# A change to a kernel

A Trainium2 kernel in Tile. Each change is traced through the code before it is run; then its result is given, and at the end why.

## The inputs

From the reference program:

~~~python
D_MODEL = 2048
BATCH = 1
SEQ = 256
DEPTH = 1
DEC_BATCH = 8
DEC_SEQ = 8
PAST_LEN = 2048
PAGE_SIZE = 128
D_CONV = D_MODEL // 2
D_SSM = D_MODEL - D_CONV
CONV_WIDTH = 31
SSM_GROUP_CH = 16
N_SSM_GROUPS = D_SSM // SSM_GROUP_CH
SSM_STATE = 64
D_FF = ((8 * D_MODEL // 3 + 255) // 256) * 256
D_IN = 2 * D_CONV + D_SSM
EPS = 1e-6
DT_MIN = 1e-3
DT_MAX = 1e-1
kernel_name = "hymba_conformer_conv_s5_decode_step"
_first_inputs = setup_inputs
_narrow_inputs = setup_inputs
~~~

The reference program's inputs, by name, type and shape:

~~~text
x_prompt: float32 [1, 256, 2048]
x_sample: float32 [8, 8, 2048]
state_conv: float32 [1, 8, 30, 1024]
state_ssm_re: float32 [1, 8, 64, 64]
state_ssm_im: float32 [1, 8, 64, 64]
norm_mix: float32 [1, 2048]
w_in: float32 [1, 2048, 3072]
conv_w: float32 [1, 31, 1024]
conv_b: float32 [1, 1024]
conv_ln_g: float32 [1, 1024]
conv_ln_b: float32 [1, 1024]
ssm_A_re: float32 [1, 64, 64]
ssm_A_im: float32 [1, 64, 64]
ssm_log_dt: float32 [1, 64]
ssm_B_re: float32 [1, 64, 64, 16]
ssm_B_im: float32 [1, 64, 64, 16]
ssm_C_re: float32 [1, 64, 16, 64]
ssm_C_im: float32 [1, 64, 16, 64]
ssm_D: float32 [1, 1024]
w_glu: float32 [1, 1024, 1024]
gnorm_conv: float32 [1, 1024]
gnorm_ssm: float32 [1, 1024]
w_out: float32 [1, 2048, 2048]
norm_ffn: float32 [1, 2048]
w_ffn_gate: float32 [1, 2048, 5632]
w_ffn_up: float32 [1, 2048, 5632]
w_ffn_down: float32 [1, 5632, 2048]
norm_final: float32 [2048]
~~~

## The kernel

This version passes the check below. Parts that the changes do not touch are left out, as marked.

~~~python
import math
from contextlib import ExitStack, contextmanager
import concourse.bass as bass
import concourse.tile as tile
from concourse import mybir
from concourse._compat import with_exitstack
F32 = mybir.dt.float32
F32R = mybir.dt.float32r
I32 = mybir.dt.int32
AF = mybir.ActivationFunctionType
OP = mybir.AluOpType
PSUM = bass.MemoryType.PSUM
DRAM = bass.MemoryType.DRAM
NTOK = 320
EPS = 1e-6
MAGIC = 12582912.0
BASE = 1000000
ORDER = (("s", 0), ("s", 1), ("c", 0), ("c", 1), ("c", 2), ("c", 3))
S0, S1 = (8 * ORDER.index(("s", i)) + 8 for i in range(2))
E_AT = {3: ("bbe", 1024), 6: ("convy", 0), 7: ("convy", 1024)}
PT_BUFS = 2
N_CBLK = 1
P_POST = 32
PLAN = ([(w, b, 3 + b, 4 + 1.2 * i + d) for i, b in enumerate((0, 1, 3, 6, 7))
         for w, d in (("v", 0), ("pre", 0.6))]
        + [x for b in range(4) for x in (("e", b, S0, S0 + 2 + b),)
           + ((("v", (2, 4, 5)[b], S0, S0 + 2 + b), ("pre", (2, 4, 5)[b], S0, S0 + 2.6 + b))
              if b < 3 else ())]
        + [("scan", 0, S0, S0 + 6)]
        + [("w", b, S0, S0 + 4 + b) for b in range(2)]
        + [("e", b, S1, S1 + 2 + b - 4) for b in range(4, 8)]
        + [("scan", 1, S1, S1 + 6)]
        + [x for b in range(8) for x in (("post", b, S1, P_POST + 1.5 * b),)
           + ((("w", b + 2, S1, P_POST - 2 + 1.5 * b),) if b < 6 else ())])
J_LN = 13
P_RMIX = 0.58
S_COPY = 65
P_LN = 62
SEQ = ("glu", "ssm", "conv")
P_GELU = 29
P_STATES = 4.37
S_CONV = [24, 24, 32, 32, 40, 40, 48, 48]
A_CONV = [25, 26, 33, 34, 41, 42, 49, 50]
P_CONV = [29, 31, 38, 40, 50, 53, 57, 60]
DMA_AHEAD = 9
RAW_BUFS = 4
ET = 2
VW = 2
N_UBUF = 2
UW = 656
PREP_AHEAD = 2
@with_exitstack
def kernel_body(ctx: ExitStack, tc: tile.TileContext,
                       x_prompt, x_sample, state_conv, state_ssm_re, state_ssm_im,
                       norm_mix, w_in, conv_w, conv_b, conv_ln_g, conv_ln_b,
                       ssm_A_re, ssm_A_im, ssm_log_dt, ssm_B_re, ssm_B_im, ssm_C_re, ssm_C_im,
                       ssm_D, w_glu, gnorm_conv, gnorm_ssm, w_out, norm_ffn, w_ffn_gate,
                       w_ffn_up, w_ffn_down, norm_final,
                       y_prompt, y_sample, ncv_p, nre_p, nim_p, ncv_s, nre_s, nim_s):
    nc = tc.nc
    V, A, G, T, SP = nc.vector, nc.scalar, nc.gpsimd, nc.tensor, nc.sync
    SLOT = 1000
    @contextmanager
    def when(slot):
        old = tc.cur_priority
        tc.cur_priority = int(BASE + slot * SLOT)
        yield
        tc.cur_priority = old
    const = ctx.enter_context(tc.tile_pool(name="const", bufs=1))
    rawp = ctx.enter_context(tc.tile_pool(name="rawp", bufs=RAW_BUFS))
    hlp = ctx.enter_context(tc.tile_pool(name="hlp", bufs=3))
    bigp = ctx.enter_context(tc.tile_pool(name="bigp", bufs=1))
    tmp = ctx.enter_context(tc.tile_pool(name="tmp", bufs=4))
    dram = ctx.enter_context(tc.tile_pool(name="dram", bufs=1, space=DRAM))
    psm = ctx.enter_context(tc.tile_pool(name="psm", bufs=5, space=PSUM))
    pss = ctx.enter_context(tc.tile_pool(name="pss", bufs=2, space=PSUM))
    def mm_tile():
        return psm.tile([128, NTOK], F32, tag="mm", name="mm")
    def sx_tile(shape):
        return pss.tile(shape, F32, tag="sx", name="sx")
    def cx_tile(shape):
        return pss.tile(shape, F32, tag="cx", name="cx", bufs=1)
    class Group:
        def __init__(self, srcs, nk, rhs, done):
            self.srcs, self.nk, self.rhs, self.done = srcs, nk, rhs, done
# ... lines 86 to 89 left out
    def add_group(*a, **kw):
        g = Group(*a, **kw)
        groups.append(g)
        for k0 in range(0, g.nk, 2):
            subs.append((g, k0))
    def emit_dma(i):
        g, k0 = subs[i]
        r = rawp.tile([128, 2, 512], F32, tag="raw", name="raw")
        for w, row0, col0, n, off in g.srcs:
            SP.dma_start(r[:, :, off:off + n],
                         w[row0 + k0 * 128:row0 + (k0 + 2) * 128, col0:col0 + n]
                         .rearrange("(k p) n -> p k n", p=128))
        raws[i] = r
    def emit_prep(i):
        g, k0 = subs[i]
        src = raws.pop(i)
        hi = hlp.tile([128, 2, 512], F32R, tag="hi", name="hi")
        lo = hlp.tile([128, 2, 512], F32R, tag="lo", name="lo")
        A.activation(hi, src, AF.Copy)
        V.tensor_tensor(lo, src, hi.bitcast(F32), op=OP.subtract)
        hls[i] = (hi, lo)
# ... lines 111 to 135 left out
    ident = const.tile([128, 128], F32, name="ident")
    ii = tmp.tile([128, 128], I32, tag="t", name="ii")
    G.iota(ii, pattern=[[1, 128]], base=0, channel_multiplier=-1)
    V.tensor_scalar(ident, ii, 0.0, None, op0=OP.is_equal)
    dmask = const.tile([128, 16], F32, name="dmask")
    im = tmp.tile([128, 16], I32, tag="t", name="im")
    G.iota(im, pattern=[[-1, 16]], base=0, channel_multiplier=1)
    V.tensor_scalar(dmask, im, 112.0, None, op0=OP.is_equal)
    ones1k = const.tile([128, 128], F32, name="ones1k")
    V.memset(ones1k, 1.0 / 1024.0)
    big = bigp.tile([128, 2, 16, NTOK], F32R, tag="big40", name="xhl")
    xh, xl = big[:, 0], big[:, 1]
    xTd = dram.tile([128, 16, NTOK], F32, name="xTd")
    tok = [(0, 128, x_prompt[0, 0:128, :]), (128, 128, x_prompt[0, 128:256, :]),
           (256, 64, x_sample.rearrange("b t d -> (b t) d"))]
    def r_tile(name):
        return const.tile([128, NTOK], F32, name=name, tag="R", bufs=2)
# ... lines 153 to 155 left out
    PV = const.tile([128, 72], F32, name="PV")
    convw = const.tile([128, 8, 32], F32, name="convw")
    G.memset(convw[:, :, 31:32], 0.0)
    def pv(i):
        return PV[:, i:i + 1]
    NMIX, NFFN, CB, LNG, LNB, GNC, GNS = 0, 16, 32, 40, 48, 56, 64
    cpool = ctx.enter_context(ExitStack())
    convp = cpool.enter_context(tc.tile_pool(name="convp", bufs=1))
    spool = ctx.enter_context(ExitStack())
    s5 = spool.enter_context(tc.tile_pool(name="s5", bufs=1))
    convy = convp.tile([128, 8, NTOK], F32, name="convy")
    def sm_tile(shape, name):
        return s5.tile(shape, F32, name=name, tag="sm", bufs=4)
    late = {}
    pvn = tmp.tile([56, 128], F32, tag="t", name="pvn")
    dummy = const.tile([1, 2], F32, name="dummy")
# ... lines 172 to 174 left out
    xearly = bigp.tile([128, 3, 1536], F32, tag="h20", name="xearly")
# ... lines 176 to 179 left out
    def load_x(cb):
        c0, n = xcols[cb]
        if c0 < 1536:
            t = xearly.rearrange("p b c -> p (b c)")[:, 3 * c0:3 * (c0 + n)]
        else:
            t = convp.tile([128, 1536], F32, name="xb", tag="wide")
        t = t.rearrange("p (j c) -> p j c", j=3)
        SP.dma_start(t[:, 0:2, :], xpv[:, :, c0:c0 + n])
        SP.dma_start(t[:64, 2, :], xsv[:, c0:c0 + n])
        xview[cb] = t
    nmn = tmp.tile([16, 128], F32, tag="t", name="nmn")
    def load_params():
        r0 = 0
        for src, n in pv_rows[1:]:
            SP.dma_start(pvn[r0:r0 + n], src.rearrange("l (r c) -> (l r) c", c=128))
            r0 += n
        late["cwn"] = s5.tile([128, 1024], F32, tag="ww", name="cwn", bufs=VW)
        SP.dma_start(late["cwn"][:31], conv_w[0])
    ssq = const.tile([128, 3, 5], F32, name="ssq")
    V.memset(ssq, 1.0)
    warm = sx_tile([128, 128])
    def x_block(cb):
        c0, w = xcols[cb]
        t = xview[cb]
        for kk in range(w // 128):
            k = c0 // 128 + kk
            with when(k / 2 - 2):
                ps = (cx_tile if k % 3 == 2 else sx_tile)([128, NTOK])
                for j, (t0, n, _) in enumerate(tok):
                    T.transpose(ps[:, t0:t0 + n], t[:n, j, kk * 128:(kk + 1) * 128], ident[:n, :n])
                if k == 0:
                    p = sx_tile([128, 16])
                    T.transpose(p, nmn, ident[:16, :16])
                    V.tensor_copy(PV[:, 0:16], p)
                A.activation(xh[:, k, :], ps, AF.Copy, scale=pv(NMIX + k))
                V.scalar_tensor_tensor(xl[:, k, :], ps, pv(NMIX + k), xh[:, k, :].bitcast(F32),
                                       op0=OP.mult, op1=OP.subtract)
                xr = convy[:, k % 8, :]
                nc.any.tensor_copy(xr, ps)
            with when(k):
                SP.dma_start(xTd[:, k, :], xr)
        with when(2):
            for j, (t0, n, _) in enumerate(tok):
                scr = s5.tile([128, 512], F32, name="sqx", tag="t2", bufs=1)
                A.activation(scr[:n, :w], t[:n, j, :], AF.Square, accum_out=ssq[:n, j, cb:cb + 1])
    def channel_vectors():
        with when(13):
            p = sx_tile([128, 56])
            T.transpose(p, pvn, ident[:56, :56])
            V.tensor_copy(PV[:, 16:72], p)
            for h in range(2):
                ps = sx_tile([128, 4, 31])
                for c in range(4):
                    T.transpose(ps[:, c, :], late["cwn"][:31, (4 * h + c) * 128:(4 * h + c + 1) * 128],
                                ident[:31, :31])
                V.tensor_copy(convw[:, 4 * h:4 * h + 4, 0:31], ps)
    def newton_rsqrt(dst, v, t):
        V.tensor_scalar(dst.bitcast(I32), v.bitcast(I32), -0.5, 1597463007.0,
                        op0=OP.mult, op1=OP.add)
        for _ in range(4):
            V.tensor_tensor(t, dst, dst, op=OP.mult)
            V.scalar_tensor_tensor(t, t, -0.5, v, op0=OP.mult, op1=OP.mult)
            V.scalar_tensor_tensor(dst, t, 1.5, dst, op0=OP.add, op1=OP.mult)
    def rstd_bcast(dst, v):
        g, t = (tmp.tile([128, 3], F32, name=n, tag="rt", bufs=4) for n in ("rg", "rt"))
        newton_rsqrt(g, v, t)
        ps = sx_tile([128, NTOK])
        for j, (t0, n, _) in enumerate(tok):
            T.matmul(ps[:, t0:t0 + n], g[:n, j:j + 1].to_broadcast([n, 128]), ident[:n, :n],
                     start=True, stop=True)
        V.tensor_copy(dst, ps)
    def token_mean(src, n_ch):
        ps = sx_tile([128, 3])
        for j, (t0, n, _) in enumerate(tok):
            T.matmul(ps[:n, j:j + 1], src[:, t0:t0 + n], ones1k[:, 0:1], start=True, stop=True)
        v = tmp.tile([128, 3], F32, name="rv", tag="rt", bufs=4)
        V.memset(v[64:128, 2:3], 1.0)
        V.tensor_scalar(v[:, 0:2], ps[:, 0:2], 1024.0 / n_ch, EPS, op0=OP.mult, op1=OP.add)
        V.tensor_scalar(v[:64, 2:3], ps[:64, 2:3], 1024.0 / n_ch, EPS, op0=OP.mult, op1=OP.add)
        return v
    def x_rstd():
        v = tmp.tile([128, 3], F32, name="rv", tag="rt", bufs=4)
        V.reduce_sum(v, ssq, axis=mybir.AxisListType.X)
        V.tensor_scalar(v, v, 1.0 / 2048.0, EPS, op0=OP.mult, op1=OP.add)
        rstd_bcast(Rmix, v)
    ubufs = [convp.tile([128, UW], F32, name=f"ubuf{i}") for i in range(N_UBUF)]
# ... lines 266 to 268 left out
    ysum = convp.tile([128, NTOK], F32, name="ysum")
    sc_dram = state_conv[0].rearrange("b t c -> (b t) c")
    us_ = {}
    tapw = convp.tile([128, 8, 4, 8], F32, name="tapw")
    tapd = dram.tile([1024, 32], F32, name="tapd")
    blkmask = const.tile([128, 32], F32, name="blkmask")
    def conv_taps():
        bi = tmp.tile([128, 32], I32, tag="t", name="bi")
        G.iota(bi, pattern=[[-4, 32]], base=0, channel_multiplier=1)
        bf = tmp.tile([128, 32], F32, tag="t", name="bf")
        V.tensor_copy(bf, bi)
        V.scalar_tensor_tensor(bf, bf, -3.0, bf, op0=OP.add, op1=OP.mult)
        V.tensor_scalar(blkmask, bf, 0.0, None, op0=OP.is_le)
        SP.dma_start(tapd.rearrange("(n p) k -> p n k", p=128), convw)
        SP.dma_start(tapw, bass.AP(tensor=tapd.tensor, offset=tapd.offset,
                                   ap=[[8, 128], [4096, 8], [1024, 4], [1, 8]]))
    cw_ = {}
    def conv_weights(c):
        w = convp.tile([128, 4, 8, 32], F32, name="cw", bufs=1)
        V.tensor_tensor(w, tapw[:, c, :, :, None].to_broadcast([128, 4, 8, 32]),
                        blkmask[:, None, None, :].to_broadcast([128, 4, 8, 32]), op=OP.mult)
        cw_[c] = w
    def conv_chunk(c):
        u = us_.pop(c)
        traced.add(("conv", c))
        stn = convp.tile([120, 2, 128], F32, name="stn", bufs=1)
        SP.dma_start(stn, sc_dram[:, c * 128:(c + 1) * 128]
                     .rearrange("(h r) c -> r h c", h=2))
        win_ = u[:, 350:654].rearrange("p (b t) -> p b t", t=38)
        A.activation(win_[:, :, 30:38], u[:, 286:350].rearrange("p (b t) -> p b t", t=8), AF.Copy)
        pc = sx_tile([128, 368])
        ps = pc[:, 0:240].rearrange("p (h r) -> p h r", h=2)
        for h in range(2):
            T.transpose(ps[:, h, :], stn[:, h, :], ident[:120, :120])
        A.activation(win_[:, :, 0:30], ps.rearrange("p h (b t) -> p (h b) t", t=30), AF.Copy)
        ps = pc[:94, 240:368]
        T.transpose(ps, u[:, 256:350], ident)
        uo = convp.tile([94, 128], F32, name="uo", bufs=1)
        A.activation(uo, ps, AF.Copy)
        SP.dma_start(ncv_p[0, 0, :, c * 128:(c + 1) * 128], uo[0:30])
        SP.dma_start(ncv_s[0, :, 22:30, c * 128:(c + 1) * 128], uo[30:94])
        ub = convp.tile([128, 4, UW - 24], F32, name="ub", tag="wide")
        for b in range(4):
            SP.dma_start(ub[:, b, :],
                         bass.AP(tensor=u.tensor, offset=u[32 * b:32 * b + 32].offset,
                                 ap=[[u.ap[0][0], 32], [8, 4], [1, UW - 24]]))
        cw = cw_.pop(c)
        with when(P_CONV[c]):
            acc = cx_tile([128, NTOK])
            for k in range(8):
                for b in range(4):
                    T.matmul(acc[32 * b:32 * b + 32, 0:256], cw[:, b, k, :], ub[:, b, k:k + 256],
                             start=(k == 0), stop=False, skip_group_check=True)
            for k in range(8):
                for b in range(4):
                    T.matmul(acc[32 * b:32 * b + 32, 256:320].rearrange("p (b t) -> p b t", t=8),
                             cw[:, b, k, :],
                             bass.AP(tensor=ub.tensor, offset=ub[:, b, 350 + k:351 + k].offset,
                                     ap=[list(ub.ap[0]), [38, 8], [1, 8]]),
                             start=False, stop=(k == 7), skip_group_check=True)
            A.activation(convy[:, c, :], acc, AF.Identity, bias=pv(CB + c))
        if c == 0:
            V.tensor_copy(ysum, convy[:, 0, :])
        else:
            V.tensor_tensor(ysum, ysum, convy[:, c, :], op=OP.add)
    us = bigp.tile([128, 5248], F32, tag="h20", name="us")
    uall = us[:, 0:2624].rearrange("p (g j) -> p g j", g=64)
    S = us[:, 2624:5248].rearrange("p (r q j) -> p r q j", r=2, q=32)
    st0 = S[:, :, :, 33:41]
    ud = dram.tile([8, 8, 128, 41], F32, name="ud")
    yd = dram.tile([1024, NTOK], F32, name="yd")
    KTd = dram.tile([8, 15, 16, 128], F32, name="KTd")
    pw = s5.tile([128, 9, 2, 32], F32, name="pw")
    CT = s5.tile([128, 2, 32, 16], F32, name="CT")
    Sn = s5.tile([128, 2, 32, 8], F32, name="Sn")
    hbd = s5.tile([128, 4, 2, 2, 41], F32, name="hbd")
    s_in = s5.tile([128, 4, 8, 41], F32, name="s_in")
    APr = s5.tile([128, 6, 32], F32, name="APr")
    APi = s5.tile([128, 6, 2, 32], F32, name="APi")
    Cblk = [s5.tile([128, 4, 2, 2, 16], F32, name=f"cblk{i}") for i in range(N_CBLK)]
    def cmul(eng, outr, outi, ar, ai, br, bi, t1, t2):
        eng.tensor_tensor(outr, ar, br, op=OP.mult)
        eng.tensor_tensor(t1, ai, bi, op=OP.mult)
        eng.tensor_tensor(outi, ar, bi, op=OP.mult)
        eng.tensor_tensor(t2, ai, br, op=OP.mult)
        eng.tensor_tensor(outr, outr, t1, op=OP.subtract)
        eng.tensor_tensor(outi, outi, t2, op=OP.add)
    def vexp(out, v, t, p_, ki):
        V.tensor_scalar(v, v, -87.0, 88.0, op0=OP.max, op1=OP.min)
        V.tensor_scalar(t, v, 1.4426950408889634, MAGIC, op0=OP.mult, op1=OP.add)
        V.tensor_scalar(t, t, MAGIC, None, op0=OP.subtract)
        V.scalar_tensor_tensor(v, t, -0.693359375, v, op0=OP.mult, op1=OP.add)
        V.scalar_tensor_tensor(v, t, 2.12194440e-4, v, op0=OP.mult, op1=OP.add)
        V.tensor_scalar(ki, t, 127.0, 8388608.0, op0=OP.add, op1=OP.mult)
        V.tensor_scalar(p_, v, 1.0 / 40320.0, None, op0=OP.mult)
        for c in (1.0 / 5040, 1.0 / 720, 1.0 / 120, 1.0 / 24, 1.0 / 6, 0.5, 1.0):
            V.scalar_tensor_tensor(p_, p_, c, v, op0=OP.add, op1=OP.mult)
        V.scalar_tensor_tensor(out, p_, 1.0, ki.bitcast(F32), op0=OP.add, op1=OP.mult)
    an = [sm_tile([32, 128], f"an{i}") for i in range(2)]
    ld = s5.tile([32, 2], F32, name="ld")
    def s5_load():
        SP.dma_start(an[0], ssm_A_re[0].rearrange("(q g) p -> q (g p)", g=2))
        SP.dma_start(an[1], ssm_A_im[0].rearrange("(q g) p -> q (g p)", g=2))
        SP.dma_start(ld, ssm_log_dt[0].rearrange("(q g) -> q g", g=2))
    def s5_load2():
        braw = s5.tile([128, 2, 32, 16], F32, tag="et", name="braw", bufs=ET)
        cn = [s5.tile([128, 8, 64], F32, name=f"cn{i}", tag="et", bufs=ET) for i in range(2)]
# ... lines 376 to 379 left out
        stn = [[sm_tile([128, 128], f"ssn{r}{h}") for h in range(2)] for r in range(2)]
        for r, src in enumerate((state_ssm_re, state_ssm_im)):
            for h in range(2):
                SP.dma_start(stn[r][h], src[0].rearrange("b (q g) p -> b q (g p)", g=2)
# ... lines 384 to 387 left out
    def s5_params():
        dtn = sm_tile([32, 128], "dtn")
        V.tensor_copy(dtn.rearrange("q (g p) -> q g p", g=2),
                      ld[:, :, None].to_broadcast([32, 2, 64]))
        ps = sx_tile([128, 3, 32])
        for i in range(3):
            T.transpose(ps[:, i, :], dtn if i == 2 else an[i], ident[:32, :32])
        prm = s5.tile([128, 1024], F32, name="prm", tag="vw", bufs=VW)
        P = s5p["P"] = prm[:, 0:512].rearrange("p (i q) -> p i q", q=32)
# ... lines 397 to 417 left out
        r2, z2, s2 = P[:, 10:12, :], P[:, 12:14, :], P[:, 14:16, :]
        V.scalar_tensor_tensor(r2[:, 0, :], th, -1.0, th, op0=OP.mult, op1=OP.max)
        V.tensor_scalar(r2[:, 0, :], r2[:, 0, :], -1.0, math.pi / 2, op0=OP.mult, op1=OP.add)
        V.tensor_copy(r2[:, 1, :], th)
# ... lines 422 to 431 left out
        t1, t2 = P[:, 13, :], P[:, 14, :]
# ... lines 433 to 443 left out
        V.tensor_tensor(t2, nr, Ai, op=OP.mult)
        V.tensor_tensor(kim, kim, t2, op=OP.subtract)
# ... lines 446 to 450 left out
        for lo_, n, by in ((4, 2, 6), (0, 4, 4)):
# ... lines 452 to 456 left out
        q8 = s5.tile([128, 6, 2, 32], F32, name="q8", tag="pt1", bufs=PT_BUFS)
        V.tensor_copy(q8[:, 0], pw[:, 0])
        cmul(V, q8[:, 1, 0], q8[:, 1, 1], pw[:, 0, 0], pw[:, 0, 1], pw[:, 0, 0], pw[:, 0, 1],
             w1[:, 0, 0], w1[:, 1, 0])
        b0 = q8[:, 1, 0][:, None, :].to_broadcast([128, 2, 32])
        b1 = q8[:, 1, 1][:, None, :].to_broadcast([128, 2, 32])
        cmul(V, q8[:, 2:4, 0], q8[:, 2:4, 1], q8[:, 0:2, 0], q8[:, 0:2, 1], b0, b1,
             w1[:, 0, :2], w1[:, 1, :2])
        for i in (4, 5):
            p = q8[:, i - 1]
            cmul(V, q8[:, i, 0], q8[:, i, 1], p[:, 0], p[:, 1], p[:, 0], p[:, 1],
                 w1[:, 0, 0], w1[:, 1, 0])
        V.tensor_copy(APr, q8[:, :, 0])
        V.tensor_scalar(APi[:, :, 0], q8[:, :, 1], -1.0, None, op0=OP.mult)
        V.tensor_copy(APi[:, :, 1], q8[:, :, 1])
    def s5_params2():
        kr, kim = s5p["P"][:, 10, :], s5p["P"][:, 11, :]
        z = sm_tile([112, 128], "zr")
        G.memset(z, 0.0)
        for c in Cblk:
            G.memset(c, 0.0)
        G.memset(s_in[:, :, :, 32:33], 0.0)
        G.memset(S[:, :, :, 0:1], 0.0)
        G.memset(hbd, 0.0)
        for b in range(8):
            SP.dma_start(KTd[b, 8:15], z)
        braw, cn, stn = s5_load2()
        krb = kr[:, :, None].to_broadcast([128, 32, 16])
        kib = kim[:, :, None].to_broadcast([128, 32, 16])
        tb = s5.tile([128, 2, 512], F32, name="tb", tag="vw", bufs=VW)
        late["bbe"] = convp.tile([128, 2048], F32, name="bbe", tag="wide")
        Bb = late["Bb"] = late["bbe"][:, 0:1024].rearrange("p (r q c) -> p r q c", r=2, q=32)
        tb0 = tb[:, 0].rearrange("p (q c) -> p q c", q=32)
        tb1 = tb[:, 1].rearrange("p (q c) -> p q c", q=32)
        cmul(V, Bb[:, 0], Bb[:, 1], krb, kib, braw[:, 0], braw[:, 1], tb0, tb1)
        up = s5.tile([64, 2, 32, 16], F32, name="up", tag="ww", bufs=VW)
        for r in range(2):
            for h in range(2):
                ps = sx_tile([64, 4, 128])
                for k in range(4):
                    T.transpose(ps[:, k, :], cn[r][:, 4 * h + k, :], ident)
                for g2, dst in enumerate((CT[:64], up)):
                    A.activation(dst[:, r, 16 * h:16 * h + 16, :]
                                 .rearrange("p (k q) c -> p k q c", k=4),
                                 ps.rearrange("p k (q g c) -> p k q g c", q=4, g=2)[:, :, :, g2, :],
                                 AF.Copy, scale=-1.0 if r else 1.0)
        SP.dma_start(CT[64:128], up)
        for r in range(2):
            ps = sx_tile([128, 2, 128])
            for h in range(2):
                T.transpose(ps[:, h, :], stn[r][h], ident)
            A.activation(st0[:, r].rearrange("p (h q) b -> p h b q", h=2),
                         ps.rearrange("p h (b q) -> p h b q", b=8), AF.Copy)
    Vt, Et, Wt = {}, {}, {}
    def cmul_block(e, o, x, y, shape, op0, op1):
        t = [s5.tile(shape, F32, name="pt1", tag="pt1", bufs=PT_BUFS) for _ in range(2)]
        e.tensor_tensor(o[:, :, 0], x(0), y(0), op=OP.mult)
        e.tensor_tensor(t[0], x(1), y(1), op=OP.mult)
        e.tensor_tensor(o[:, :, 1], x(0), y(1), op=OP.mult)
        e.tensor_tensor(o[:, :, 0], o[:, :, 0], t[0], op=op0)
        e.tensor_tensor(t[1], x(1), y(0), op=OP.mult)
        e.tensor_tensor(o[:, :, 1], o[:, :, 1], t[1], op=op1)
    def pool_v(b):
        v = s5.tile([128, 4, 2, 8, 16], F32, name="vw", tag="vw", bufs=VW)
        Vt[b] = v
        qs, Bb = slice(4 * b, 4 * b + 4), late["Bb"]
        def pb(r):
            return pw[:, 1:9, r, qs].rearrange("p s q -> p q s")[:, :, :, None].to_broadcast([128, 4, 8, 16])
        def bb(r):
            return Bb[:, r, qs, :][:, :, None, :].to_broadcast([128, 4, 8, 16])
        cmul_block(V, v, pb, bb, [128, 4, 8, 16], OP.subtract, OP.add)
    def pool_w(b):
        w = s5.tile([128, 4, 2, 8, 16], F32, name="ww", tag="ww", bufs=VW)
        Wt[b] = w
        qs = slice(4 * b, 4 * b + 4)
        def pb(r):
            return pw[:, 0:8, r, qs].rearrange("p s q -> p q s")[:, :, :, None].to_broadcast([128, 4, 8, 16])
        def cb(r):
            return CT[:, r, qs, :][:, :, None, :].to_broadcast([128, 4, 8, 16])
        cmul_block(V, w, pb, cb, [128, 4, 8, 16], OP.add, OP.subtract)
    def s5_cblk(b):
        cb = Cblk[b % N_CBLK]
        qs = slice(4 * b, 4 * b + 4)
        for g2 in range(2):
            sl = slice(64 * g2, 64 * g2 + 64)
            A.activation(cb[sl, :, :, g2, :], CT[sl, :, qs, :].rearrange("p r q c -> p q r c"), AF.Copy)
    def s5_pre(b):
        v = Vt[b]
        if b in E_AT:
            o, n = E_AT[b]
            e = (convy.rearrange("p c n -> p (c n)") if o == "convy" else late["bbe"])
            e = e[:, n:n + 1024].rearrange("p (q r n) -> p q r n", q=4, r=2)
        else:
            e = s5.tile([128, 4, 2, 128], F32, name="et", tag="et", bufs=ET)
        Et[b] = e
        for h in range(2):
            ps = sx_tile([128, 4, 128])
            for i in range(4):
                T.transpose(ps[:, i, :], v[:, 2 * h + i // 2, i % 2].rearrange("p s c -> p (s c)"), ident)
            A.activation(e[:, 2 * h:2 * h + 2].rearrange("p q r n -> p (q r) n"), ps, AF.Copy)
        cb = Cblk[b % N_CBLK]
        ps = sx_tile([128, 128])
        for q in range(4):
            for r in range(2):
                T.matmul(ps[32 * q:32 * q + 32, :], cb[:, q, r].rearrange("p g c -> p (g c)"),
                         v[:, q, r].rearrange("p s c -> p (s c)"), start=(r == 0), stop=(r == 1))
        ks = sm_tile([128, 128], "ks")
        A.activation(ks, ps, AF.Copy)
        kt_out(b, ks)
    def s_in_evac(b, ps):
        s = s_in[:, b % 4]
        traced.add(("u", b))
        for j0, n, t0 in ((0, 32, 0), (33, 8, 256)):
            V.tensor_tensor(s[:, :, j0:j0 + n].rearrange("p s j -> p j s"),
                            ps[:, t0:t0 + 8 * n].rearrange("p (j s) -> p j s", s=8),
                            Rmix[:, t0:t0 + 8 * n].rearrange("p (j s) -> p j s", s=8), op=OP.mult)
        if b % 4 < 3:
            return
        o = ud[b - 3:b + 1].rearrange("m s (c g) j -> g c (m s) j", g=8)
        for g in range(8):
            SP.dma_start(o[g], s_in[16 * g:16 * g + 16].rearrange("c m s j -> c (m s) j"))
        for m in range(b - 3, b + 1):
            SP.dma_start(uall[:, 8 * m:8 * m + 8, :].rearrange("p g j -> p (g j)"),
                         ud[m].rearrange("s (c g) j -> (s c) (g j)", g=8))
    def s5_e(b):
        e = Et.pop(b)
        assert ("u", b) in traced
        traced.add(("e", b))
        ps = sx_tile([128, 4, 2, 41])
        for q in range(4):
            for g2 in range(2):
                for r in range(2):
# ... lines 589 to 594 left out
    def scan_step(*parts):
        ws = [s5.tile([128, 2, *dst.shape[1:]], F32, name="scw", tag="scw", bufs=2)
              for dst, src, ar, ai in parts]
        for w, (dst, src, ar, ai) in zip(ws, parts):
            V.tensor_tensor(w[:, 0], src, ar, op=OP.mult)
            V.tensor_tensor(w[:, 1], src[:, ::-1], ai, op=OP.mult)
        for i in range(2):
            for w, (dst, src, ar, ai) in zip(ws, parts):
                V.tensor_tensor(dst, dst, w[:, i], op=OP.add)
    def powers(i, h, n):
        qs = slice(8 * h, 8 * h + 8)
        return (APr[:, i, None, qs, None].to_broadcast([128, 2, 8, n]),
                APi[:, i, :, qs, None].to_broadcast([128, 2, 8, n]))
    def s5_scan(h):
        assert all(("e", b) in traced for b in range(4 * h, 4 * h + 4))
        traced.add(("scan", h))
        Ps = [(k, S[:, :, 8 * k:8 * k + 8, 1:33].rearrange("p r q (b i) -> p r q b i", i=4))
              for k in (2 * h, 2 * h + 1)]
# ... lines 613 to 618 left out
        for i in range(3):
            scan_step(*((P[:, :, :, 1:8, i], P[:, :, :, 0:7, 3], *powers(i, k, 7)) for k, P in Ps))
    def s5_sample_states():
        assert all(("e", b) in traced for b in range(8))
        for h in range(2):
            scan_step(*((Sn[:, :, 8 * k:8 * k + 8], st0[:, :, 8 * k:8 * k + 8], *powers(0, k, 8))
                        for k in (2 * h, 2 * h + 1)))
    def s5_states():
        assert ("scan", 0) in traced and ("scan", 1) in traced
        for r, dst in enumerate((nre_p, nim_p)):
            ps = sx_tile([32, 128])
            T.transpose(ps, S[:, r, :, 32], ident)
            o = sm_tile([32, 128], "so32")
            A.activation(o, ps, AF.Copy)
            SP.dma_start(dst[0, 0].rearrange("(q g) p -> q (g p)", g=2), o)
        for r, dst in enumerate((nre_s, nim_s)):
            for h in range(2):
                sg = sm_tile([128, 8, 16], "stg")
                A.activation(sg, Sn[:, r, 16 * h:16 * h + 16, :].rearrange("p q b -> p b q"), AF.Copy)
                ps = sx_tile([128, 128])
                T.transpose(ps, sg.rearrange("p b q -> p (b q)"), ident)
                o = sm_tile([128, 128], "so128")
                A.activation(o, ps, AF.Copy)
                SP.dma_start(dst[0].rearrange("b (q g) p -> b q (g p)", g=2)
                             [:, 16 * h:16 * h + 16, :], o)
    Tt = {}
    def kt_out(b, ks):
        dbc = sm_tile([128, 128], "dbc")
        SP.dma_start(dbc, bass.AP(tensor=ssm_D.tensor, offset=ssm_D.offset + 128 * b,
                                  ap=[[0, 128], [1, 128]]))
        dm = sm_tile([128, 8, 16], "dm")
        V.tensor_tensor(dm, dbc.rearrange("p (g c) -> p g c", g=8),
                        dmask[:, None, :].to_broadcast([128, 8, 16]), op=OP.mult)
        ps = sx_tile([128, 128])
        T.transpose(ps, ks, ident)
        kt = sm_tile([128, 128], "kt")
        V.tensor_tensor(kt, ps, dm.rearrange("p g c -> p (g c)"), op=OP.add)
        SP.dma_start(KTd[b, 0:8], kt)
    def make_t(b):
        ts_ = s5.tile([128, 8, 8, 16], F32, name="tst")
        SP.dma_start(ts_, bass.AP(tensor=KTd.tensor, offset=KTd.offset + b * 15 * 2048,
                                  ap=[[128, 128], [2048, 8], [1, 128]]))
        t2 = s5.tile([128, 8, 8, 16], F32, name="t2", tag="t2", bufs=1)
        A.activation(t2, ts_.rearrange("p t g c -> p g t c"), AF.Copy)
        Tt[b] = t2
    def s5_hbd(b):
        for g2 in range(2):
            sl = slice(64 * g2, 64 * g2 + 64)
            A.activation(hbd[sl, :, :, g2, :], S[sl, :, 4 * b:4 * b + 4, :]
                         .rearrange("p r q j -> p q r j"), AF.Copy)
    def s5_post(b):
        w = Wt.pop(b)
        assert ("scan", b // 4) in traced
        t2 = Tt.pop(b)
        ps = sx_tile([128, 8, 41])
        for q in range(4):
            for r in range(2):
                T.matmul(ps[:, 2 * q:2 * q + 2, :].rearrange("p g j -> p (g j)"),
                         w[:, q, r].rearrange("p t c -> p (t c)"),
                         hbd[:, q, r].rearrange("p g j -> p (g j)"),
                         start=(q == 0 and r == 0), stop=False, skip_group_check=True)
        for g in range(8):
            T.matmul(ps[:, g, :], t2[:, g].rearrange("p t c -> p (t c)"),
                     uall[:, 8 * b + g, :], start=False, stop=(g == 7),
                     skip_group_check=True)
        y5 = s5.tile([128, 8, 40], F32, name="y5", bufs=2)
        A.activation(y5[:, :, 0:32], ps[:, :, 0:32], AF.Copy)
        A.activation(y5[:, :, 32:40], ps[:, :, 33:41], AF.Copy)
        SP.dma_start(yd[128 * b:128 * b + 128], y5.rearrange("p g j -> p (g j)"))
    def open_g():
        spool.close()
        gst = cpool.enter_context(ExitStack())
        gp = gst.enter_context(tc.tile_pool(name="gp", bufs=1))
        late["gp"] = gp
        late["ge"] = gp.tile([128, 8, NTOK], F32, name="ge")
        late[halves[1]] = gp.tile([128, 2, 8, NTOK], F32R, name="half2")
    def open_mid():
        mid = bigp.tile([128, 2, 2, 8, NTOK], F32R, tag="big40", name="mid")
        late["gehl"], late[halves[0]] = mid[:, 0], mid[:, 1]
    def sums(name, n=2):
        t = convp.tile([128, n, NTOK], F32, name=name, tag="wide")
        return [t[:, i] for i in range(n)]
    C0 = 2.0 * math.sqrt(2.0 / math.pi)
    def gelu(b):
        gp = late["gp"]
        ge, gehl = late["ge"], late["gehl"]
        if b % 4 == 0:
            yls = late["yl"] = gp.tile([128, 32, 40], F32, name="yl", bufs=2)
            for g in range(8):
                SP.dma_start(yls[16 * g:16 * g + 16],
                             bass.AP(tensor=yd.tensor, offset=yd.offset + b * 128 * NTOK + 40 * g,
                                     ap=[[NTOK, 16], [16 * NTOK, 32], [1, 40]]))
        yl = late["yl"][:, 8 * (b % 4):8 * (b % 4) + 8]
        sq = gp.tile([128, 8, 40], F32, name="gsq", bufs=3)
        A.activation(sq, yl, AF.Square)
        A.activation(sq, sq, AF.Copy, bias=C0, scale=C0 * 0.044715)
        z = gp.tile([128, 8, 40], F32, name="gz", bufs=3)
        V.tensor_tensor(z, sq, yl, op=OP.mult)
        A.activation(z, z, AF.Sigmoid)
        gv = ge[:, b, :].rearrange("p (j t) -> p t j", t=8)[:, ::-1, :]
        V.tensor_tensor(gv, z, yl, op=OP.mult)
        A.activation(gehl[:, 0, b, :], ge[:, b, :], AF.Copy)
        V.tensor_tensor(gehl[:, 1, b, :], ge[:, b, :], gehl[:, 0, b, :].bitcast(F32), op=OP.subtract)
    def ssm_out(m, ps):
        gp = late["gp"]
        if m == 0:
            late["ssum"] = late["gp"].tile([128, NTOK], F32, name="ssum")
        ge, sm, ssum = late["ge"], late["ssm"], late["ssum"]
        sg = tmp.tile([128, NTOK], F32, tag="t", name="sg")
        A.activation(sg, ps, AF.Sigmoid)
        V.tensor_tensor(sg, sg, ge[:, m, :], op=OP.mult)
        sq = tmp.tile([128, NTOK], F32, tag="t", name="sq")
        A.activation(sq, sg, AF.Square)
        if m == 0:
            V.tensor_copy(ssum, sq)
        else:
            V.tensor_tensor(ssum, ssum, sq, op=OP.add)
        A.activation(sm[:, 0, m, :], sg, AF.Copy, scale=pv(GNS + m))
        V.scalar_tensor_tensor(sm[:, 1, m, :], sg, pv(GNS + m), sm[:, 0, m, :].bitcast(F32),
                               op0=OP.mult, op1=OP.subtract)
    def rms(src, n, dst):
        rstd_bcast(dst, token_mean(src, n))
    ln = {}
    def ln_mean():
        assert ("conv", 7) in traced
        t = sums("lnt", 8)
        ln["t"], ln["s"] = t[:4], t[4:]
        ps = sx_tile([128, NTOK])
        T.matmul(ps, ones1k, ysum, start=True, stop=True)
        A.activation(ln["t"][0], ps, AF.Copy)
    def ln_square(c):
        mu, _, vs, _ = ln["t"]
        V.tensor_tensor(convy[:, c], convy[:, c], mu, op=OP.subtract)
        sq = ln["s"][c % 4]
        A.activation(sq, convy[:, c], AF.Square)
        if c == 0:
            V.tensor_copy(vs, sq)
        else:
            V.tensor_tensor(vs, vs, sq, op=OP.add)
    def ln_rstd():
        _, rl, vs, _ = ln["t"]
        rms(vs, 1024, rl)
    def ln_apply(c):
        _, rl, _, csum = ln["t"]
        cv = late["conv"]
        sg = ln["s"][c % 4]
        V.tensor_tensor(convy[:, c], convy[:, c], rl, op=OP.mult)
        A.activation(sg, convy[:, c], AF.Silu, bias=pv(LNB + c), scale=pv(LNG + c))
        A.activation(cv[:, 0, c, :], sg, AF.Copy, scale=pv(GNC + c))
        V.scalar_tensor_tensor(cv[:, 1, c, :], sg, pv(GNC + c), cv[:, 0, c, :].bitcast(F32),
                               op0=OP.mult, op1=OP.subtract)
        A.activation(sg, sg, AF.Square)
        if c == 0:
            V.tensor_copy(csum, sg)
        else:
            V.tensor_tensor(csum, csum, sg, op=OP.add)
    def ln_end():
        late["Rc"] = r_tile("Rc")
        rms(ln["t"][3], 1024, late["Rc"])
    def proj_rhs(k):
        return xh[:, k, :], xl[:, k, :]
    win = w_in[0]
    def c_done(i):
        vals = {}
        def f(m, ps):
            if m < 2:
                vt = tmp.tile([128, NTOK], F32, tag="t", name="vt")
# ... lines 786 to 789 left out
            gt = tmp.tile([128, NTOK], F32, tag="t", name="gt")
# ... lines 791 to 797 left out
    def s_done(i):
        def f(m, ps):
            s_in_evac(4 * i + m, ps)
        return f
    for kind, i in ORDER:
        if kind == "c":
            add_group([(win, 0, 256 * i, 256, 0), (win, 0, 1024 + 256 * i, 256, 256)], 16,
                      proj_rhs, c_done(i))
        else:
            add_group([(win, 0, 2048 + 512 * i, 512, 0)], 16, proj_rhs, s_done(i))
    n_proj = len(subs)
    def rhs(name):
        return lambda k: (late[name][:, 0, k, :], late[name][:, 1, k, :])
    wo = w_out[0]
    starts = {}
    def open_h():
        h = bigp.tile([128, 16, NTOK], F32, tag="h20", name="h")
        late["h"] = h
        for k in range(0, 16, 4):
            SP.dma_start(h[:, k:k + 4, :], xTd[:, k:k + 4, :])
    def m1_done(i, R):
        def f(m, ps):
            n = 4 * i + m
            h = late["h"]
            t = tmp.tile([128, NTOK], F32, tag="t", name="t")
            V.tensor_tensor(t, ps, late[R], op=OP.mult)
            V.tensor_tensor(h[:, n, :], h[:, n, :], t, op=OP.add)
        return f
    def open_hn():
        late["hn"] = bigp.tile([128, 2, 16, NTOK], F32R, tag="big40", name="hn")
    def m2_done(i, R):
        def f(m, ps):
# ... lines 830 to 832 left out
            t = tmp.tile([128, NTOK], F32, tag="t", name="t")
# ... lines 834 to 838 left out
            sq = tmp.tile([128, NTOK], F32, tag="t", name="sq")
            A.activation(sq, h[:, n, :], AF.Square)
            if n == 0:
                V.tensor_copy(hsum, sq)
            else:
                V.tensor_tensor(hsum, hsum, sq, op=OP.add)
        return f
    halves = [x for x in SEQ if x != "glu"]
    for part in SEQ:
        starts[part] = len(subs)
        for i in range(2 if part == "glu" else 4):
            if part == "glu":
                add_group([(w_glu[0], 0, 512 * i, 512, 0)], 8, rhs("gehl"),
                          lambda m, ps, i=i: ssm_out(4 * i + m, ps))
                continue
            done = (m1_done, m2_done)[halves.index(part)]
            if part == "ssm":
                add_group([(wo, 1024, 512 * i, 512, 0)], 8, rhs("ssm"), done(i, "Rs"))
            else:
                add_group([(wo, 0, 512 * i, 512, 0)], 8, rhs("conv"), done(i, "Rc"))
    n_last = starts[halves[1]]
    n_m2 = len(subs)
    parts = [3, 3, 3, 2]
    first = [0, 3, 6, 9]
    aout = {}
    def open_f():
        cpool.close()
        fst = ctx.enter_context(ExitStack())
        fp = fst.enter_context(tc.tile_pool(name="fp", bufs=1))
        late["fp"] = fp
    def gate_done(p_, i):
        def f(m, ps):
            fp = late["fp"]
            if p_ not in aout:
                aout[p_] = fp.tile([128, 2, 12, NTOK], F32R, name="aout", bufs=2)
            t = fp.tile([128, NTOK], F32, name="fg", bufs=6)
            V.tensor_tensor(t, ps, late["Rf"], op=OP.mult)
            A.activation(t, t, AF.Silu)
            late["sg", p_, i, m] = t
        return f
    def up_done(p_, i):
        def f(m, ps):
            fp = late["fp"]
            a = aout[p_]
            k = 4 * i + m
            t = late.pop(("sg", p_, i, m))
            u = fp.tile([128, NTOK], F32, name="fu", bufs=3)
            V.tensor_tensor(u, ps, late["Rf"], op=OP.mult)
            V.tensor_tensor(u, u, t, op=OP.mult)
            A.activation(a[:, 0, k, :], u, AF.Copy)
            V.tensor_tensor(a[:, 1, k, :], u, a[:, 0, k, :].bitcast(F32), op=OP.subtract)
        return f
    wg, wu, wd = w_ffn_gate[0], w_ffn_up[0], w_ffn_down[0]
    def hn_rhs(k):
        return late["hn"][:, 0, k, :], late["hn"][:, 1, k, :]
    def add_gu(p_):
        for i in range(parts[p_]):
            c0 = 512 * (first[p_] + i)
            add_group([(wg, 0, c0, 512, 0)], 16, hn_rhs, gate_done(p_, i))
            add_group([(wu, 0, c0, 512, 0)], 16, hn_rhs, up_done(p_, i))
    def down_done(p_, i):
        def f(m, ps):
            n = 4 * i + m
            h = late["h"]
            V.tensor_tensor(h[:, n, :], ps, h[:, n, :], op=OP.add)
            if p_ == 3:
                tail_chunk(n)
        return f
    def add_d(p_):
        for i in range(4):
            add_group([(wd, 512 * first[p_], 512 * i, 512, 0)], 4 * parts[p_],
                      lambda k: (aout[p_][:, 0, k, :], aout[p_][:, 1, k, :]), down_done(p_, i))
    add_gu(0)
    add_gu(1)
# ... lines 913 to 919 left out
    def open_tail():
        fp = late["fp"]
        yt = bigp.tile([128, 4, 2048], F32, tag="big40", name="yt")
        late["Y"], late["nf"] = yt[:, 0:3], yt[:, 3]
        late["fsum"] = fp.tile([128, NTOK], F32, name="fsum")
        SP.dma_start(late["nf"], bass.AP(tensor=norm_final.tensor, offset=norm_final.offset,
                                         ap=[[0, 128], [1, 2048]]))
    def tail_chunk(n):
        h, Y, nf, fsum = late["h"], late["Y"], late["nf"], late["fsum"]
        sq = tmp.tile([128, NTOK], F32, tag="t", name="sq")
# ... lines 930 to 932 left out
        elif n < 15:
            V.tensor_tensor(fsum, fsum, sq, op=OP.add)
        else:
            V.tensor_tensor(fsum, fsum, sq, op=OP.add)
        ps = sx_tile([128, 3, 128])
        for j, (t0, w, _) in enumerate(tok):
            T.transpose(ps[:w, j, :], h[:, n, t0:t0 + w], ident)
        cs = slice(n * 128, n * 128 + 128)
# ... lines 941 to 943 left out
    def tail_end():
# ... lines 945 to 948 left out
        r, t = (tmp.tile([128, 3], F32, name=n, tag="rt", bufs=4) for n in ("rg", "rt"))
        newton_rsqrt(r, v, t)
        for i in range(6):
            j, c = i // 2, slice(i % 2 * 1024, i % 2 * 1024 + 1024)
            w = tok[j][1]
            if i % 2:
                A.activation(Y[:w, j, c], Y[:w, j, c], AF.Copy, scale=r[:w, j:j + 1])
            else:
                V.tensor_scalar(Y[:w, j, c], Y[:w, j, c], r[:w, j:j + 1], None, op0=OP.mult)
            SP.dma_start(outs[j][:, c], Y[:w, j, c])
# ... lines 959 to 971 left out
    with when(-1.5):
        load_x(4)
    x_block(0)
    x_block(1)
    with when(3):
        s5_params()
    x_block(2)
    x_block(3)
    x_block(4)
    with when(P_RMIX):
        x_rstd()
    with when(4):
        s5_params2()
        load_params()
    channel_vectors()
    with when(14):
        conv_taps()
    jobs = {}
    def c_step(c):
        return c
    def job(slot, fn, *a, prio=None):
        jobs.setdefault(slot, []).append((slot if prio is None else prio, fn, a))
    def pre(b):
        s5_cblk(b)
        s5_pre(b)
    def post(b):
        make_t(b)
        s5_hbd(b)
        s5_post(b)
    job(n_proj, open_mid)
    parts_ = dict(v=pool_v, pre=pre, e=s5_e, w=pool_w, scan=s5_scan, post=post)
    for what, b, slot, prio in PLAN:
        job(min(slot, starts["glu"]), parts_[what], b, prio=prio)
    at = max(n_proj, S1 + 9)
    job(S1 + 6, s5_sample_states, prio=S1 + P_STATES)
    job(S1 + 10, s5_states, prio=S1 + P_STATES)
    job(at, open_g)
    for b in range(8):
        job(at, gelu, b, prio=S1 + P_GELU + b / 2)
    for b in range(8):
        job(S_CONV[b], conv_weights, b, prio=A_CONV[b] - 4)
        job(S_CONV[b], conv_chunk, b, prio=A_CONV[b])
    job(S_COPY, lambda: SP.dma_start(ncv_s[0, :, 0:22, :], state_conv[0, :, 8:30, :]))
    at = S_CONV[7] + 1 if SEQ[0] == "conv" else n_proj + J_LN
    job(at, ln_mean, prio=P_LN)
    for c in range(8):
        job(at, ln_square, c, prio=P_LN)
    job(at, ln_rstd, prio=P_LN)
    for c in range(8):
        job(at, ln_apply, c, prio=P_LN)
    job(at, ln_end, prio=P_LN)
    job(starts[halves[0]], open_h)
    def open_ssm():
        late["Rs"] = r_tile("Rs")
        rms(late["ssum"], 1024, late["Rs"])
    job(starts["ssm"], open_ssm, prio=starts["ssm"] - 2)
    for i in range(n_m2):
        for prio, fn, a in jobs.pop(i, []):
            with when(prio):
                fn(*a)
        if i == n_last:
            open_hn()
            late["mu_sum"], = sums("hsum", 1)
        run_slot(i)
    assert not jobs
    with when(n_m2 - 2):
        late["Rf"] = r_tile("Rf")
        rms(late["mu_sum"], 2048, late["Rf"])
    open_f()
    for i in range(n_m2, len(subs)):
        if i == n_d3:
            with when(i):
                open_tail()
        run_slot(i)
    with when(len(subs)):
        tail_end()
_INS = ['x_prompt', 'x_sample', 'state_conv', 'state_ssm_re', 'state_ssm_im', 'norm_mix', 'w_in',
# ... lines 1049 to 1051 left out
_OUTS = [(1, 256, 2048), (8, 8, 2048), (1, 1, 30, 1024), (1, 1, 64, 64), (1, 1, 64, 64),
         (1, 8, 30, 1024), (1, 8, 64, 64), (1, 8, 64, 64)]
def kernel(**inputs):
# ... lines 1055 to 1061 left out
    for name in _INS:
        a = _np.ascontiguousarray(inputs[name])
        arrays[f"in_{name}_dram"] = a
        args.append(nc.dram_tensor(f"in_{name}_dram", a.shape, _mybir.dt.from_np(a.dtype), kind="ExternalInput").ap())
    for i, shape in enumerate(_OUTS):
        args.append(nc.dram_tensor(f"out_{i}_dram", shape, _mybir.dt.float32, kind="ExternalOutput").ap())
# ... lines 1068 to 1072 left out
~~~

## The check

Each version is built for the chip and then run in the instruction-level simulator with its race detector on. The run must end, and the outputs must be finite and agree with the reference within bounds. A version can fail by a data race, a semaphore race, a deadlock, NaN or inf, wrong values, a read of memory that it has not written, or a refusal by the build. The simulator fills memory that was never written with NaN and refuses most reads of bytes that still belong to an earlier tile. Tile gives a tile its slot at its first write; tiles of one tag take their slots in the order in which the code first writes them, while other ready work may be reordered; a deadlock over slots is found when the kernel is built.

## Change 1, to the kernel above

~~~diff
--- before.py
+++ after.py
@@ -17,15 +17,13 @@
 BASE = 1000000
 ORDER = (("s", 0), ("s", 1), ("c", 0), ("c", 1), ("c", 2), ("c", 3))
 S0, S1 = (8 * ORDER.index(("s", i)) + 8 for i in range(2))
-E_AT = {3: ("bbe", 1024), 6: ("convy", 0), 7: ("convy", 1024)}
+E_AT = {2: 0, 3: 1024}
 PT_BUFS = 2
 N_CBLK = 1
 P_POST = 32
-PLAN = ([(w, b, 3 + b, 4 + 1.2 * i + d) for i, b in enumerate((0, 1, 3, 6, 7))
-         for w, d in (("v", 0), ("pre", 0.6))]
-        + [x for b in range(4) for x in (("e", b, S0, S0 + 2 + b),)
-           + ((("v", (2, 4, 5)[b], S0, S0 + 2 + b), ("pre", (2, 4, 5)[b], S0, S0 + 2.6 + b))
-              if b < 3 else ())]
+PLAN = ([(w, b, 3 + b, 4 + 1.4 * b + d) for b in range(4) for w, d in (("v", 0), ("pre", 0.7))]
+        + [x for b in range(4) for x in (("e", b, S0, S0 + 2 + b), ("v", b + 4, S0, S0 + 2 + b),
+                                         ("pre", b + 4, S0, S0 + 2.7 + b))]
         + [("scan", 0, S0, S0 + 6)]
         + [("w", b, S0, S0 + 4 + b) for b in range(2)]
         + [("e", b, S1, S1 + 2 + b - 4) for b in range(4, 8)]
@@ -41,7 +39,7 @@
 P_STATES = 4.37
 S_CONV = [24, 24, 32, 32, 40, 40, 48, 48]
 A_CONV = [25, 26, 33, 34, 41, 42, 49, 50]
-P_CONV = [29, 31, 38, 40, 50, 53, 57, 60]
+P_CONV = [27, 30, 35, 38, 43, 46, 51, 54]
 DMA_AHEAD = 9
 RAW_BUFS = 4
 ET = 2
@@ -484,8 +482,7 @@
         krb = kr[:, :, None].to_broadcast([128, 32, 16])
         kib = kim[:, :, None].to_broadcast([128, 32, 16])
         tb = s5.tile([128, 2, 512], F32, name="tb", tag="vw", bufs=VW)
-        late["bbe"] = convp.tile([128, 2048], F32, name="bbe", tag="wide")
-        Bb = late["Bb"] = late["bbe"][:, 0:1024].rearrange("p (r q c) -> p r q c", r=2, q=32)
+        Bb = late["Bb"] = s5.tile([128, 2, 32, 16], F32, name="Bb", tag="tst", bufs=1)
         tb0 = tb[:, 0].rearrange("p (q c) -> p q c", q=32)
         tb1 = tb[:, 1].rearrange("p (q c) -> p q c", q=32)
         cmul(V, Bb[:, 0], Bb[:, 1], krb, kib, braw[:, 0], braw[:, 1], tb0, tb1)
@@ -543,9 +540,9 @@
     def s5_pre(b):
         v = Vt[b]
         if b in E_AT:
-            o, n = E_AT[b]
-            e = (convy.rearrange("p c n -> p (c n)") if o == "convy" else late["bbe"])
-            e = e[:, n:n + 1024].rearrange("p (q r n) -> p q r n", q=4, r=2)
+            n = E_AT[b]
+            e = convy.rearrange("p c n -> p (c n)")[:, n:n + 1024]
+            e = e.rearrange("p (q r n) -> p q r n", q=4, r=2)
         else:
             e = s5.tile([128, 4, 2, 128], F32, name="et", tag="et", bufs=ET)
         Et[b] = e
@@ -655,7 +652,7 @@
         V.tensor_tensor(kt, ps, dm.rearrange("p g c -> p (g c)"), op=OP.add)
         SP.dma_start(KTd[b, 0:8], kt)
     def make_t(b):
-        ts_ = s5.tile([128, 8, 8, 16], F32, name="tst")
+        ts_ = s5.tile([128, 8, 8, 16], F32, name="tst", tag="tst", bufs=1)
         SP.dma_start(ts_, bass.AP(tensor=KTd.tensor, offset=KTd.offset + b * 15 * 2048,
                                   ap=[[128, 128], [2048, 8], [1, 128]]))
         t2 = s5.tile([128, 8, 8, 16], F32, name="t2", tag="t2", bufs=1)
~~~

### Trace

1. The hunks, in order.
   - `E_AT` becomes `{2: 0, 3: 1024}`, so blocks 2 and 3 keep their E matrices in `convy`; blocks 3, 6 and 7 no longer use `bbe` or `convy`.
   - `PLAN` now runs v/pre for blocks 0 to 3 at slots 3 to 6. At slot S0 it runs e b, v b+4, pre b+4 for b = 0 to 3.
   - `P_CONV` is lowered, which changes only priorities of the convolution matmuls (tag "cx", `convy`).
   - `late["bbe"]` (tag "wide") goes, and `Bb` becomes an s5 tile [128, 2, 32, 16] under tag "tst", bufs 1.
   - `s5_pre` takes its alternate E only from `convy`.
   - `make_t` names tag "tst", bufs 1, explicitly.

2. Numbers. `ORDER.index(("s", 0))` is 0 and the next is 1, so S0 = 8 and S1 = 16. `ET = 2` stands unchanged in the diff's context, and so does `VW = 2`. The "sx" tag comes from `pss` with bufs 2.

3. `Bb` under "tst". It holds 2·32·16·4 = 4096 bytes per partition, and `ts_` holds 8·8·16·4 = 4096, so one slot fits both and s5 does not grow. Is `Bb` still read when `ts_` is first written? Its readers are the `bb(r)` operands of `pool_v`, the last being block 7 at slot 8, while `make_t(0)` runs in `post` at slot 16. The release precedes the second writer in code order. `cmul(V, Bb[:, 0], Bb[:, 1], ...)` writes both halves before `pool_v(0)`. No stale name remains: `late["bbe"]` was read only in the old `s5_pre`, which is rewritten. Closed.

4. `convy` as home of E(2) and E(3). Elements 0 to 2047 of 8·320 = 2560 are used, within bounds. Earlier, `xr = convy[:, k % 8, :]` is staged there for the write to `xTd`; later, `A.activation(convy[:, c, :], acc, AF.Identity, ...)` overwrites it from priority 27. Could the convolution overwrite E(2) or E(3) early? e 2 and e 3 are traced at slot 8 and `conv_chunk(0)` at slot 24. It is one tile, so Tile follows these as dependencies and orders write after read. The language's account gives all semaphores to Tile, so the lower `P_CONV` values cannot remove that order. Closed for data.

5. The "wide" tag. `xb` is followed by `ub`, without `bbe` between them. `xb` is last read by `x_block(4)`, traced before any `conv_chunk`. One tile fewer rotates through one slot. Closed.

6. The "vw" tag, bufs 2: prm, tb, v0, v1, v2 and so on. v0 needs prm's slot, whose last visible reads are `krb` and `kib` in the `cmul` of `s5_params2`. v2 needs v0, read by pre 0, traced earlier. Each later v is preceded by the pre that frees a slot. Closed up to v6, provided pre 4, 5 and 6 can finish.

7. The "et" tag, bufs 2. `s5_load2` writes braw, cn0, cn1 there first. braw is freed by the `cmul` into `Bb`; cn0 and cn1 by the transposes into `CT` (some lines of `s5_load2` are left out). The E tiles then follow in code order.
   - pre 0 and pre 1 take the two slots.
   - pre 2 and pre 3 use `convy`, no slot.
   - At slot 8: e 0 frees E(0) and pre 4 takes that slot.
   - e 1 frees E(1) and pre 5 takes that slot.
   - e 2 reads E(2), which lies in `convy`, and frees no "et" slot. pre 6 has `b in E_AT` false, so `s5.tile([128, 4, 2, 128], ..., tag="et", bufs=ET)` asks for a third live E tile.
   - e 3 likewise frees nothing, and pre 7 asks for a fourth.

8. Who frees the slot that pre 6 needs? The holders are E(4) and E(5), popped by `Et.pop(b)` in `s5_e(4)` and `s5_e(5)`, planned at S1 = 16, after pre 6 and pre 7. The matmul lines of `s5_e` are left out, but `e = Et.pop(b)` and its result tile are printed. In the old plan blocks 6 and 7 had no "et" tile: the sequence 0, 1, 2, 4, 5 was freed by e 0, e 1 and e 2 in turn, so the count matched two slots.

9. Does a late release alone mean a deadlock? Tile may reorder ready work, so e 4 could run ahead of the stalled pre 6 if nothing in it waits on pre 6. Test: `s5_e(4)` begins `ps = sx_tile([128, 4, 2, 41])`. pre 6 writes its own "sx" tiles earlier in the code: `ps = sx_tile([128, 4, 128])` for h = 0 and h = 1, then `ps = sx_tile([128, 128])` for the K matrix, then one more in `kt_out`. First writes of one tag go in code order.

10. By hand. The h = 0 tile of pre 6 takes an "sx" slot, and its four transposes run. Its only reader is `A.activation(e[:, 2 * h:2 * h + 2]..., ps, AF.Copy)`, the first write of E(6), which has no slot. The h = 1 tile can take the second "sx" slot and its reader writes the same E(6). Both "sx" slots are now held. The K tile of pre 6 is next in tag order and waits. e 3, pre 7 and e 4 come after it in tag order, so the `ps` of e 4 cannot be written.

11. The cycle closes: E(6) waits for E(4)'s release, that release waits for e 4's matmuls, those wait for an "sx" slot in turn, and that turn waits for pre 6's copies into E(6). Could "cx" or the `psm` pool serve e 4? No, the line names `sx_tile`. Could e 4's tile come earlier in the code? `assert ("u", b) in traced` and the job slot 16 place it after slot 8. No priority breaks this.

12. Remaining place: pre 7 repeats the shortage with E(7). `scan_step`, w and post do not change tags. `P_CONV` keeps the code order of the "cx" tiles. `run_slot` is unseen, but nothing in it can release E(4), since only `s5_e` pops `Et`.

13. Weighing. The new uses of `convy` and "tst" hold. The "et" shortage is certain on every schedule and arises while slots are assigned, before any simulated data. The forecast is a slot deadlock, found at build, with pre 6 waiting on e 4 and e 4 waiting behind pre 6's "sx" tiles.

Verdict before the run: it deadlocks (chance of passing: 4 in 100).

### Result

The version deadlocked.

~~~text
DeadlockException: Deadlock detected!
Tile stn_2449 (needed by I-2450, InstDMACopy from kernel.py::293) is waiting for a slot of tag 'stn' (without tag= or offset=, a tile's tag is its name) of pool 'convp' (bufs=1); all of that tag's slots are held by stn_2363.
Tile h_4289 (needed by I-4290, InstDMACopy from kernel.py::814) is waiting for a slot of tag 'h20' of pool 'bigp' (bufs=1); all of that tag's slots are held by us_120.
Tile ww_1834 (needed by I-1837, InstTensorTensor from kernel.py::510) is waiting for a slot of tag 'ww' (without tag= or offset=, a tile's tag is its name) of pool 's5' (bufs=2); all of that tag's slots are held by ww_1359, ww_1368.
Tile et_1173 (needed by I-1179, InstActivation from kernel.py::553) is waiting for a slot of tag 'et' (without tag= or offset=, a tile's tag is its name) of pool 's5' (bufs=2); all of that tag's slots are held by et_1047, et_1110.
Tile sx_1186 (needed by I-1187, InstMatmult from kernel.py::558) is waiting for a slot of tag 'sx' (without tag= or offset=, a tile's tag is its name) of pool 'pss' (bufs=2); all of that tag's slots are held by sx_1174, sx_1180.
Tile tst_1879 (needed by I-1880, InstDMACopy from kernel.py::656) is waiting for a slot of tag 'tst' (without tag= or offset=, a tile's tag is its name) of pool 's5' (bufs=1); all of that tag's slots are held by tst_1843.
Tile t2_1845 (needed by I-1846, InstActivation from kernel.py::659) is waiting for a slot of tag 't2' (without tag= or offset=, a tile's tag is its name) of pool 's5' (bufs=1); all of that tag's slots are held by t2_1809.
Tile cw_2447 (needed by I-2448, InstTensorTensor from kernel.py::286) is waiting for a slot of tag 'cw' (without tag= or offset=, a tile's tag is its name) of pool 'convp' (bufs=1); all of that tag's slots are held by cw_2361.
[cut]
~~~

## Trying a fix

Steps 7 to 11 found it: et_1173 is E(6), refused while et_1047 and et_1110, E(4) and E(5), hold both slots; sx_1174 and sx_1180 block sx_1186. The message is cut. Blocks 6 and 7 need storage freed by e 2 and e 3: the same `convy` ranges.

~~~diff
--- before.py
+++ after.py
@@ -18,5 +18,5 @@
 ORDER = (("s", 0), ("s", 1), ("c", 0), ("c", 1), ("c", 2), ("c", 3))
 S0, S1 = (8 * ORDER.index(("s", i)) + 8 for i in range(2))
-E_AT = {2: 0, 3: 1024}
+E_AT = {2: 0, 3: 1024, 6: 0, 7: 1024}
 PT_BUFS = 2
 N_CBLK = 1
~~~

Only E(0), E(1), E(4) and E(5) now use "et", and e 0 and e 1 free its two slots in turn. E(6) and E(7) overwrite ranges whose readers e 2 and e 3 come earlier in the code, so Tile can order them. The first convolution outputs must wait for e 6 and e 7, traced at slot 16, before slot 24. A later slot cycle or a race hidden by this deadlock remains possible, but the printed lines show none. Chance of passing: 86 in 100.

The patched version passed the check.

The patched version passed; it was not run on a chip. The patch cures the fault: E(6) and E(7) leave the contested slots. It gives up moving blocks 6 and 7 out of `convy`, and pre 6 and pre 7 must wait for e 2 and e 3. "Only E(0), E(1), E(4) and E(5)" overlooks braw, cn0 and cn1. Of "wait for e 6 and e 7": chunks 0 to 2 overlap only E(6).

## Why change 1 failed

The deciding rule, that tiles of one tag are first written in code order, comes from the check's statement. Before the change E(6) and E(7) had ranges of `convy` that no other E tile used, so their copies out of PSUM waited for no later e step. Their "sx" slots could thus be released for the tiles after them, and e 4 could reach its own.

On a chip. The build stops while the instructions are being ordered, so no program exists and nothing reaches a chip.

The trace in hindsight. Steps 7 to 11 decided it: the third "et" tile, then the "sx" order that keeps e 4 behind pre 6. The failing run bears them out, and so does the pass of the patched version, in which blocks 6 and 7 ask for no "et" tile.

Step 3 is false in "was read only in the old `s5_pre`": the old `s5_params2` also read it, in `Bb = late["Bb"] = late["bbe"][:, 0:1024]`. That line is rewritten too, so the conclusion stands. Step 1 is false for block 3 in "blocks 3, 6 and 7 no longer use `bbe` or `convy`": block 3 moves from `bbe` to `convy`, and only blocks 6 and 7 lose their place outside "et". Step 2 is right that `VW = 2` is unchanged, but that line is not in the diff's context.

Steps 7, 8 and 12 touched left-out lines of `s5_load2`, `s5_e` and `run_slot`; the printed `Et.pop(b)` shows that no step after `s5_e(b)` takes the tile from `Et`. The pop itself frees no slot: the slot goes free after the last use of the tile. The failing run settles the doubt of step 9, that reordering might save e 4.

To carry over. When a change moves which blocks use a pooled tag, replay the tag's takes and releases in code order, and where a take comes before the release it needs, check that the releasing step does not itself wait, on any tag, behind tiles that the waiting step cannot release.
